# Software-pipelined vector-engine schedule in the combine stage: weighted sums, layer-norm statistics and normalisation across neighbouring tiles

A Trainium2 kernel in raw Bass, reviewed for correctness before it was run.

## The reference

~~~python
import jax, jax.numpy as jnp
from jax import lax
import numpy as np
D_MODEL = 1024
BATCH = 1
SEQ = 4096
DEPTH = 1
CHUNK = 64
N_META = 16
WINDOW = 128
WIN_CHUNKS = WINDOW // CHUNK
HEAD_DIM = 64
N_Q_HEADS = 8
N_KV_HEADS = 2
Q_PER_KV = N_Q_HEADS // N_KV_HEADS
ATTN_WIDTH = N_Q_HEADS * HEAD_DIM
KV_WIDTH = N_KV_HEADS * HEAD_DIM
CONV_WIDTH = D_MODEL // 2
CONV_K = 3
N_BRANCH = 2
N_GROUPS = 4
EXPERTS_PER_GROUP = 8
N_EXPERTS = N_GROUPS * EXPERTS_PER_GROUP
TOP_K = 2
EXPERT_HIDDEN = D_MODEL // 2
LN_EPS = 1e-5
NEG_INF = -1e30
IN_WIDTHS = (ATTN_WIDTH, KV_WIDTH, KV_WIDTH, CONV_WIDTH, CONV_WIDTH, CONV_WIDTH, N_BRANCH * D_MODEL)
IN_COLS = sum(IN_WIDTHS)
IN_SPLITS = tuple(int(c) for c in np.cumsum(IN_WIDTHS)[:-1])
kernel_name = "hybrid_swa_sink_shortconv_hiermoe_deepnorm"
def _layernorm(x, g, b):
    xf = x.astype(jnp.float32)
    mu = jnp.mean(xf, axis=-1, keepdims=True)
    var = jnp.mean(jnp.square(xf - mu), axis=-1, keepdims=True)
    y = (xf - mu) * lax.rsqrt(var + LN_EPS) * g.astype(jnp.float32) + b.astype(jnp.float32)
    return y.astype(x.dtype)
def _alibi_slopes():
    s = 2.0 ** (-8.0 * (np.arange(N_Q_HEADS) + 1) / N_Q_HEADS)
    return jnp.asarray(s, dtype=jnp.float32).reshape(N_KV_HEADS, Q_PER_KV)
def _alibi_bias(qpos, kpos, valid):
    dist = jnp.abs(qpos[:, :, None] - kpos[:, None, :]).astype(jnp.float32)
    bias = -_alibi_slopes()[:, :, None, None, None] * dist
    return jnp.where(valid[:, None, :], bias, NEG_INF)
def _sink_attend(q, k, v, bias, sinks):
    s = jnp.einsum('bnqkgd,bnskd->bkgnqs', q.astype(jnp.float32), k.astype(jnp.float32))
    s = s * (HEAD_DIM ** -0.5) + bias
    sink = sinks.astype(jnp.float32).reshape(N_KV_HEADS, Q_PER_KV)[None, :, :, None, None, None]
    sink = jnp.broadcast_to(sink, s.shape[:-1] + (1,))
    p = jax.nn.softmax(jnp.concatenate([s, sink], axis=-1), axis=-1)[..., :-1]
    o = jnp.einsum('bkgnqs,bnskd->bnqkgd', p, v.astype(jnp.float32))
    return o.astype(q.dtype)
def _window_attention(q, k, v, sinks):
    B, L, _ = q.shape
    S = L - N_META
    nc = S // CHUNK
    q = q.reshape(B, L, N_KV_HEADS, Q_PER_KV, HEAD_DIM)
    k = k.reshape(B, L, N_KV_HEADS, HEAD_DIM)
    v = v.reshape(B, L, N_KV_HEADS, HEAD_DIM)
    qm, km, vm = q[:, :N_META], k[:, :N_META], v[:, :N_META]
    mpos = jnp.arange(N_META)
    bias_m = _alibi_bias(mpos[None], mpos[None], jnp.ones((1, N_META), dtype=bool))
    o_meta = _sink_attend(qm[:, None], km[:, None], vm[:, None], bias_m, sinks)[:, 0]
    qr = q[:, N_META:].reshape(B, nc, CHUNK, N_KV_HEADS, Q_PER_KV, HEAD_DIM)
    kr = k[:, N_META:].reshape(B, nc, CHUNK, N_KV_HEADS, HEAD_DIM)
    vr = v[:, N_META:].reshape(B, nc, CHUNK, N_KV_HEADS, HEAD_DIM)
    shifts = list(range(WIN_CHUNKS - 1, 0, -1))
    def _band(t, tm):
        pad = ((0, 0), (0, 0), (0, 0), (0, 0), (0, 0))
        parts = [jnp.broadcast_to(tm[:, None], (B, nc, N_META, N_KV_HEADS, HEAD_DIM))]
        for j in shifts:
            parts.append(jnp.pad(t, ((0, 0), (j, 0)) + pad[2:])[:, :nc])
        parts.append(t)
        return jnp.concatenate(parts, axis=2)
    kb, vb = _band(kr, km), _band(vr, vm)
    cidx = jnp.arange(nc)[:, None]
    cpos = N_META + cidx * CHUNK + jnp.arange(CHUNK)[None]
    kpos = jnp.concatenate([jnp.broadcast_to(mpos[None], (nc, N_META))]
                           + [cpos - j * CHUNK for j in shifts] + [cpos], axis=1)
    valid = jnp.concatenate([jnp.ones((nc, N_META), dtype=bool)]
                            + [jnp.broadcast_to(cidx >= j, (nc, CHUNK)) for j in shifts]
                            + [jnp.ones((nc, CHUNK), dtype=bool)], axis=1)
    o_real = _sink_attend(qr, kb, vb, _alibi_bias(cpos, kpos, valid), sinks)
    return jnp.concatenate([o_meta.reshape(B, N_META, ATTN_WIDTH),
                            o_real.reshape(B, S, ATTN_WIDTH)], axis=1)
def _causal_depthwise_conv(u, w):
    return lax.conv_general_dilated(u, w[:, None, :].astype(u.dtype), window_strides=(1,),
                                    padding=[(CONV_K - 1, 0)],
                                    dimension_numbers=('NWC', 'WIO', 'NWC'),
                                    feature_group_count=u.shape[-1])
def _mixer(h, w_in, sinks, conv_w, w_attn_out, w_conv_out, w_o):
    proj = h @ w_in
    q, k, v, cb, cc, ch, gates = jnp.split(proj, IN_SPLITS, axis=-1)
    y_attn = _window_attention(q, k, v, sinks) @ w_attn_out
    y_conv = (cb * _causal_depthwise_conv(cc * ch, conv_w)) @ w_conv_out
    g = jax.nn.sigmoid(gates.astype(jnp.float32)).astype(h.dtype)
    g_attn, g_conv = jnp.split(g, N_BRANCH, axis=-1)
    return (g_attn * y_attn + g_conv * y_conv) @ w_o
def _hier_moe(h, w_rg, b_rg, w_re, b_re, w_gate, w_up, w_down):
    B, L, D = h.shape
    xt = h.reshape(-1, D)
    T = xt.shape[0]
    g_prob = jax.nn.softmax((xt @ w_rg + b_rg).astype(jnp.float32), axis=-1)
    g_top, g_idx = lax.top_k(g_prob, 1)
    e_logits = (xt @ w_re + b_re).astype(jnp.float32).reshape(T, N_GROUPS, EXPERTS_PER_GROUP)
    sel = jnp.broadcast_to(g_idx[:, :, None], (T, 1, EXPERTS_PER_GROUP))
    e_in = jnp.take_along_axis(e_logits, sel, axis=1)[:, 0]
    e_top, e_loc = lax.top_k(e_in, TOP_K)
    weight = g_top * jax.nn.softmax(e_top, axis=-1)
    eid = (g_idx * EXPERTS_PER_GROUP + e_loc).reshape(-1)
    tok = jnp.repeat(jnp.arange(T), TOP_K)
    order = jnp.argsort(eid)
    sizes = jnp.bincount(eid, length=N_EXPERTS).astype(jnp.int32)
    tok_s = tok[order]
    xs = xt[tok_s]
    a = jax.nn.silu(lax.ragged_dot(xs, w_gate, sizes)) * lax.ragged_dot(xs, w_up, sizes)
    ys = lax.ragged_dot(a, w_down, sizes) * weight.reshape(-1)[order][:, None].astype(h.dtype)
    out = jnp.zeros_like(xt).at[tok_s].add(ys)
    return out.reshape(B, L, D)
def setup_inputs(seed: int = 0) -> dict:
    key = jax.random.key(seed)
    ks = jax.random.split(key, 24)
    f32 = jnp.float32
    beta = (8.0 * DEPTH) ** -0.25
    nrm = lambda k, shape, s: jax.random.normal(k, shape, f32) * s
    D = D_MODEL
    col_scale = np.ones((IN_COLS,), np.float32)
    v0 = ATTN_WIDTH + KV_WIDTH
    col_scale[v0:v0 + KV_WIDTH] = beta
    w_in = nrm(ks[2], (DEPTH, D, IN_COLS), D ** -0.5) * jnp.asarray(col_scale)
    return {
        "x": nrm(ks[0], (BATCH, SEQ, D), 1.0),
        "meta_tokens": nrm(ks[1], (N_META, D), 1.0),
        "ln0_g": 1.0 + nrm(ks[3], (D,), 0.02),
        "ln0_b": nrm(ks[4], (D,), 0.02),
        "w_in": w_in,
        "attn_sinks": nrm(ks[5], (DEPTH, N_Q_HEADS), 1.0),
        "conv_w": nrm(ks[6], (DEPTH, CONV_K, CONV_WIDTH), CONV_K ** -0.5),
        "w_attn_out": nrm(ks[7], (DEPTH, ATTN_WIDTH, D), beta * ATTN_WIDTH ** -0.5),
        "w_conv_out": nrm(ks[8], (DEPTH, CONV_WIDTH, D), beta * CONV_WIDTH ** -0.5),
        "w_o": nrm(ks[9], (DEPTH, D, D), beta * D ** -0.5),
        "ln1_g": 1.0 + nrm(ks[10], (DEPTH, D), 0.02),
        "ln1_b": nrm(ks[11], (DEPTH, D), 0.02),
        "w_router_group": nrm(ks[12], (DEPTH, D, N_GROUPS), D ** -0.5),
        "b_router_group": nrm(ks[13], (DEPTH, N_GROUPS), 0.01),
        "w_router_expert": nrm(ks[14], (DEPTH, D, N_EXPERTS), D ** -0.5),
        "b_router_expert": nrm(ks[15], (DEPTH, N_EXPERTS), 0.01),
        "w_exp_gate": nrm(ks[16], (DEPTH, N_EXPERTS, D, EXPERT_HIDDEN), D ** -0.5),
        "w_exp_up": nrm(ks[17], (DEPTH, N_EXPERTS, D, EXPERT_HIDDEN), D ** -0.5),
        "w_exp_down": nrm(ks[18], (DEPTH, N_EXPERTS, EXPERT_HIDDEN, D), beta * EXPERT_HIDDEN ** -0.5),
        "ln2_g": 1.0 + nrm(ks[19], (DEPTH, D), 0.02),
        "ln2_b": nrm(ks[20], (DEPTH, D), 0.02),
    }
def reference(x, meta_tokens, ln0_g, ln0_b, w_in, attn_sinks, conv_w, w_attn_out, w_conv_out,
              w_o, ln1_g, ln1_b, w_router_group, b_router_group, w_router_expert,
              b_router_expert, w_exp_gate, w_exp_up, w_exp_down, ln2_g, ln2_b):
    alpha = (2.0 * DEPTH) ** 0.25
    B = x.shape[0]
    meta = jnp.broadcast_to(meta_tokens[None].astype(x.dtype), (B, N_META, D_MODEL))
    h = _layernorm(jnp.concatenate([meta, x], axis=1), ln0_g, ln0_b)
    for l in range(DEPTH):
        mix = _mixer(h, w_in[l], attn_sinks[l], conv_w[l], w_attn_out[l], w_conv_out[l], w_o[l])
        h = _layernorm(alpha * h + mix, ln1_g[l], ln1_b[l])
        ffn = _hier_moe(h, w_router_group[l], b_router_group[l], w_router_expert[l],
                        b_router_expert[l], w_exp_gate[l], w_exp_up[l], w_exp_down[l])
        h = _layernorm(alpha * h + ffn, ln2_g[l], ln2_b[l])
    return h[:, N_META:]
_drawn_inputs = setup_inputs
def setup_inputs(seed=0):
    import zlib
    import numpy as np
    out = dict(_drawn_inputs(seed))
    spreads = {}
    factors = {'meta_tokens': 64.0,
     'attn_sinks': 33.031,
     'b_router_group': 27.268,
     'b_router_expert': 22.361,
     'ln2_g': 8.065,
     'ln2_b': 8.377,
     'w_attn_out': 4.239}
    for name, (base, spread) in spreads.items():
        noise = np.random.default_rng([zlib.crc32(name.encode()), seed]).standard_normal(out[name].shape)
        drawn = base * np.exp(spread * noise) if base else spread * noise
        out[name] = __import__('jax').numpy.asarray(drawn.astype(out[name].dtype))
    for name, factor in factors.items():
        out[name] = (out[name] * factor).astype(out[name].dtype)
    return out
~~~

## The kernel before

This version passed the check below.

Parts that the change does not touch are left out, as marked.

~~~python
import concourse.bass as bass
from concourse import mybir
from contextlib import ExitStack
import math
FP32 = mybir.dt.float32
F32R = mybir.dt.float32r
I32 = mybir.dt.int32
ALU = mybir.AluOpType
ACT = mybir.ActivationFunctionType
AX = mybir.AxisListType.X
P = 128
ALPHA = 2.0 ** 0.25
LN_EPS = 1e-5
NEG_INF = -1e30
CHUNK = 64
HEAD = 64
HEADS = 8
PAIRS = HEADS // 2
TAPS = 3
TOK = 512
TILES = TOK // P
def hold(eng, sem, value):
    eng.wait_ge(sem, value)
    eng.nop(nofuse=True)
def layernorm_stats(v, rows, x, stats, moments, ln_step, step0, ln_moments):
    half = x.shape[1] // 2
    v.bn_stats(stats[0:rows, 0, :], x[:, 0:half])
    v.bn_stats(stats[0:rows, 1, :], x[:, half:2 * half]).then_inc(ln_step, 1)
    hold(v, ln_step, step0 + 1)
    v.bn_aggr(moments[0:rows, :], stats[0:rows, :, :]).then_inc(ln_moments, 1)
def rsqrt(po, rows, moments, rstd, minus_half, ln_rstd, count):
    po.tensor_scalar(rstd[0:rows, :], moments[0:rows, 1:2], LN_EPS, None, ALU.add).then_inc(ln_rstd, 1)
    po.wait_ge(ln_rstd, count + 1)
    po.tensor_tensor(rstd[0:rows, :], rstd[0:rows, :], minus_half[0:rows, :], ALU.pow).then_inc(ln_rstd, 1)
def mixer(nc, t, x, w_in, w_attn_out, w_conv_out, w_o, h1):
    D = x.shape[1]
    S = x.shape[0]
    KD = D // P
    BLOCKS = S // TOK
    AW = w_attn_out.shape[0]
    CW = w_conv_out.shape[0]
    KA, KC = AW // P, CW // P
    KVW = 128
    META = t["meta"].shape[0]
    PREV = META + CHUNK
    KEYS = PREV + P
# ... lines 47 to 62 left out
    N = len(strips)
    RAW = 5
# ... lines 65 to 68 left out
    UNITS = 2 * TILES
# ... lines 70 to 76 left out
    NOUT = len(outputs)
# ... lines 78 to 96 left out
    with ExitStack() as ctx:
        def sb(name, shape, dt=FP32):
            return ctx.enter_context(nc.sbuf_tensor(name, shape, dt))
        def sem(name):
            return ctx.enter_context(nc.semaphore(name))
# ... lines 102 to 155 left out
        banks = [ctx.enter_context(nc.psum_tensor(f"bank{i}", [P, TOK], FP32)) for i in range(8)]
# ... lines 157 to 159 left out
        with ExitStack() as c1, nc.Block() as block:
            def sem1(name):
                return c1.enter_context(nc.semaphore(name))
# ... lines 163 to 192 left out
            def _(po):
# ... lines 194 to 220 left out
                for n, (rows, xx) in enumerate(lns):
                    po.wait_ge(ln_moments, n + 1)
                    rsqrt(po, rows, moments, rstd, minus_half, ln_rstd, 2 * n)
                    po.wait_ge(ln_normed, n + 1)
                    po.tensor_tensor(xx, xx, g0[0:rows, :], ALU.mult).then_inc(ln_scaled, 1)
                    po.wait_ge(ln_scaled, n + 1)
                    po.tensor_tensor(xx, xx, b0[0:rows, :], ALU.add).then_inc(ln_done, 1)
            @block.vector
            def _(v):
# ... lines 230 to 234 left out
                for n, (rows, xx) in enumerate(lns):
                    v.wait_ge(meta_in if n == 0 else x_in, 16)
                    layernorm_stats(v, rows, xx, stats, moments, ln_step, n, ln_moments)
                    v.wait_ge(ln_moments, n + 1)
                    v.wait_ge(ln_rstd, 2 * n + 2)
                    v.tensor_scalar(xx, xx, moments[0:rows, 0:1], rstd[0:rows, 0:1], ALU.subtract, ALU.mult)\
                     .then_inc(ln_normed, 1)
# ... lines 242 to 245 left out
                    else:
                        for half in range(2):
# ... lines 248 to 250 left out
                            v.tensor_tensor(hT_lo[dst], tp[q % 2][:, :].rearrange("p (k c) -> p k c", k=4),
                                            hT_hi[dst].bitcast(FP32), ALU.subtract).then_inc(tp_taken_dve, 1)
                v.memset(h[:, :, :], 0.0)
                for n, (kind, i) in enumerate(meta_strips):
# ... lines 255 to 277 left out
            def _(pe):
                pe.wait_ge(ident_ready, 1)
                pe.wait_ge(ln_done, 1)
                for k in range(KD):
                    mm = pe.transpose(tp[0][:, k * META:(k + 1) * META], hm[:, k * P:(k + 1) * P],
                                      ident[0:META, 0:META])
                mm.then_inc(tp_ready, 1)
                for n in range(1, len(lns)):
                    pe.wait_ge(ln_done, n + 1)
                    for half in range(2):
                        q = 2 * (n - 1) + half
# ... lines 289 to 332 left out
        HX_AT = {WO0 + i: i for i in range(2 * TILES)}
        LNS = 2 * TILES
# ... lines 335 to 339 left out
        with nc.Block() as block:
            @block.sync
            def _(sp):
                with sp.Fori(0, BLOCKS) as b:
                    for s, (kind, i) in enumerate(strips):
# ... lines 345 to 347 left out
                        if s - 3 in LN1_AT:
                            i1 = LN1_AT[s - 3]
                            hold(sp, ln_done, b * LNS + i1 + 1)
                            sp.dma_start(h1[bass.ds(b * TOK + i1 * P, P), :], h[:, i1, :]).then_inc(h1_out[i1], 16)
                        if s - 8 in LN1_AT:
                            i1 = LN1_AT[s - 8]
                            hold(sp, h_copied, b * TILES + i1 + 1)
                            nxt = (b + 1) % BLOCKS
                            sp.dma_start(xs[:, i1, :], x[bass.ds(nxt * TOK + i1 * P, P), :]).then_inc(x_in[i1], 16)
                for i1 in range(TILES):
                    sp.wait_ge(ln_done, BLOCKS * LNS + i1 + 1)
                    sp.dma_start(h1[BLOCKS * TOK + i1 * P:BLOCKS * TOK + (i1 + 1) * P, :], h[:, i1, :])\
                      .then_inc(h1_out[i1], 16)
# ... lines 361 to 363 left out
            def _(po):
                def scale(n, i1, rows, gain, shift):
                    hold(po, ln_moments, n + 1)
                    rsqrt(po, P, moments, rstd, minus_half, ln_rstd, 2 * n)
                    po.wait_ge(ln_normed, n + 1)
                    po.tensor_tensor(rows[:, i1, :], rows[:, i1, :], gain[:, :], ALU.mult).then_inc(ln_scaled, 1)
                    po.wait_ge(ln_scaled, n + 1)
                    po.tensor_tensor(rows[:, i1, :], rows[:, i1, :], shift[:, :], ALU.add).then_inc(ln_done, 1)
                with po.Fori(0, BLOCKS) as b:
                    for i1 in range(TILES):
# ... lines 374 to 455 left out
            DVE_STEPS = 3 * UNITS + 1 + TILES + 2 * TILES + 4 * KC
            @block.vector
            def _(v):
                def layernorm(n, i1, rows):
                    layernorm_stats(v, P, rows[:, i1, :], stats, moments, ln_step, n, ln_moments)
                    v.wait_ge(ln_moments, n + 1)
                    v.wait_ge(ln_rstd, 2 * n + 2)
                    v.tensor_scalar(rows[:, i1, :], rows[:, i1, :], moments[:, 0:1], rstd[:, 0:1],
                                    ALU.subtract, ALU.mult).then_inc(ln_normed, 1)
                v.sem_inc(lo_ready, RAW)
                v.sem_inc(strip_done, 2)
# ... lines 467 to 470 left out
                with v.Fori(0, BLOCKS) as b:
# ... lines 472 to 476 left out
                    def split_lo(s):
                        v.wait_ge(hi_ready, b * N + s + 1)
                        v.tensor_tensor(w_lo[:, s % 2, :], raw[:, s % RAW, :], w_hi[:, s % 2, :].bitcast(FP32),
                                        ALU.subtract).then_inc(lo_ready, 1)
                    def output(s, part=0):
                        n = out_no[(s, part)]
# ... lines 483 to 493 left out
                    for s, (kind, i) in enumerate(strips):
# ... lines 495 to 502 left out
                        if n >= 4 and n % 2 == 0 and (n - 4) // 2 < TILES:
                            tt = (n - 4) // 2
                            v.wait_ge(oThi_ready, b * TILES + tt + 1)
                            v.tensor_tensor(oT_lo[:, :, tt * P:(tt + 1) * P],
                                            quad[3][:, :].rearrange("p (k c) -> p k c", k=KA),
                                            oT_hi[:, :, tt * P:(tt + 1) * P].bitcast(FP32),
                                            ALU.subtract).then_inc(oTlo_ready, 1)
                        if 0 <= n < UNITS:
                            tt, half = n // 2, n % 2
# ... lines 512 to 558 left out
                        if kind == "cb":
# ... lines 560 to 564 left out
                            v.tensor_tensor(zT_lo[:, i, :], work[3][:, 0:TOK], zT_hi[:, i, :].bitcast(FP32),
                                            ALU.subtract).then_inc(zlo_ready, 1)
                        if kind == "out":
                            taken_by_act(s - 1)
# ... lines 569 to 576 left out
                            v.tensor_tensor(mT_lo[:, i, :], work[2][:, 0:TOK], mT_hi[:, i, :].bitcast(FP32),
                                            ALU.subtract).then_inc(mlo_ready, 1)
                        if 1 <= n <= UNITS:
                            v.wait_ge(pT_ready, b * UNITS + n)
                            v.tensor_copy(pTb[0:PREV, (n - 1) % 2, :], tp[1][0:PREV, :]).then_inc(pTb_taken, 1)
                        if s in HX_AT:
# ... lines 583 to 586 left out
                            v.tensor_tensor(hT_lo[dst], tp[q % 2][:, :].rearrange("p (k c) -> p k c", k=4),
                                            hT_hi[dst].bitcast(FP32), ALU.subtract).then_inc(hx_lo, 1)
                        if kind == "wo" and i % 4 == 3:
                            half = i // 4
                            if half == 0:
                                v.wait_ge(h_copied, b * TILES + TILES)
                            for tt in range(TILES):
# ... lines 594 to 598 left out
                                v.scalar_tensor_tensor(out=part, in0=part, scalar=ALPHA, in1=quad[tt][:, :],
                                                       op0=ALU.mult, op1=ALU.add).then_inc(wo_taken, 1)
                    assert steps[0] == DVE_STEPS
                v.wait_ge(wo_taken, BLOCKS * 2 * TILES + 1)
# ... lines 603 to 605 left out
            def _(pe):
                def product(out, hi, lo, x_hi, x_lo, first, last):
                    pe.matmul(out, hi, x_hi, start=first, stop=False)
                    pe.matmul(out, hi, x_lo, start=False, stop=False)
                    return pe.matmul(out, lo, x_hi, start=False, stop=last)
                with pe.Fori(0, BLOCKS) as b:
                    pe.wait_ge(hx_lo, b * 2 * TILES + 1)
                    for s, (kind, i) in enumerate(strips):
# ... lines 614 to 688 left out
                        else:
# ... lines 690 to 693 left out
                            for part, (x_hi, x_lo, k0, ks) in enumerate(parts):
                                no = out_no[(s, part)]
                                pe.wait_ge(pj_taken[no % 2], b * (NOUT // 2) + no // 2 + 1)
                                for k in range(ks):
                                    w = slice((k0 + k) * P, (k0 + k + 1) * P)
                                    mm = product(pj[no % 2][:, :], w_hi[:, s % 2, w], w_lo[:, s % 2, w],
                                                 x_hi[:, k, :], x_lo[:, k, :], k == 0, k == ks - 1)
                                mm.then_inc(strip_done if part == len(parts) - 1 else branch_ready, 1)
                        if 1 <= n <= UNITS:
                            buf = (n - 1) % 2
# ... lines 704 to 714 left out
                        if s in HX_AT:
                            q = HX_AT[s]
                            pe.wait_ge(ln_done, b * LNS + TILES + q // 2 + 1)
                            if q >= 2:
                                pe.wait_ge(hx_lo, b * 2 * TILES + q)
# ... lines 720 to 723 left out
def route(nc, t, h1, keep):
    S, D = h1.shape[0] - TOK, h1.shape[1]
    KD = D // P
    NT = S // P
    G, E = t["w_rg"].shape[1], t["w_re"].shape[1]
    EG = E // G
    L = G + E
    slot1, slot2, weight1, weight2, slot_token, bounds, slot_tiles = keep
    MT = slot_tiles
    RING = 4
    assert NT % RING == 0
    with ExitStack() as ctx:
        def sb(name, shape, dt=FP32):
            return ctx.enter_context(nc.sbuf_tensor(name, shape, dt))
        def sem(name):
            return ctx.enter_context(nc.semaphore(name))
# ... lines 740 to 764 left out
        OH = 4
        hot_lo, hot_hi = sb("r_hot_lo", [P, OH, P]), sb("r_hot_hi", [P, OH, MT])
        tp = [ctx.enter_context(nc.psum_tensor(f"r_tp{i}", [P, TOK], FP32)) for i in range(2)]
        lg = [ctx.enter_context(nc.psum_tensor(f"r_lg{i}", [P, L], FP32)) for i in range(2)]
        ranks = [ctx.enter_context(nc.psum_tensor(f"r_rank{i}", [P, TOK], FP32)) for i in range(2)]
        totals = [ctx.enter_context(nc.psum_tensor(f"r_totals{i}", [P, TOK], FP32)) for i in range(2)]
# ... lines 771 to 782 left out
        with nc.Block() as block:
            @block.sync
            def _(sp):
# ... lines 786 to 790 left out
                with sp.Fori(0, NT // RING) as i:
                    for u in range(RING):
                        hold(sp, tpT_ready, i * 2 * RING + 2 * u + 2)
                        sp.dma_start(rows[:, u, :], h1[bass.ds(i * RING * P + TOK + u * P, P), :]).then_inc(rows_in[u], 16)
            @block.gpsimd
            def _(po):
# ... lines 797 to 832 left out
            def _(v):
# ... lines 834 to 844 left out
                with v.Fori(0, NT // RING) as i:
                    for u in range(RING):
# ... lines 847 to 850 left out
                        v.tensor_tensor(logits[:, bass.ds(i * RING + u, 1), :], lg[u % 2][:, :].unsqueeze(1),
                                        b_r[:, :].unsqueeze(1), ALU.add).then_inc(lg_taken, 1)
                v.wait_ge(lg_taken, NT + 2)
                v.wait_ge(tables, 5)
# ... lines 855 to 863 left out
                link(v.tensor_reduce(gmax[:, :], g_logits, AX, ALU.max))
                v.tensor_tensor(gdiff[:, :, :], g_logits, over(gmax[:, :], G), ALU.subtract).then_inc(gdiff_ready, 1)
                first_best(g_logits, gmax, G, group)
                v.wait_ge(gexp_ready, 1)
# ... lines 868 to 873 left out
                link(v.tensor_tensor(by_group(inside[:, :, :]), by_group(inside[:, :, :]), spread(penalty[:, :, :]),
                                     ALU.add))
                link(v.tensor_reduce(best1[:, :], inside[:, :, :], AX, ALU.max))
                first_best(inside[:, :, :], best1, E, hot1)
                link(v.scalar_tensor_tensor(out=inside[:, :, :], in0=hot1[:, :, :], scalar=3 * NEG_INF,
                                            in1=inside[:, :, :], op0=ALU.mult, op1=ALU.add))
                link(v.tensor_reduce(best2[:, :], inside[:, :, :], AX, ALU.max))
                v.tensor_tensor(gap[:, :], best2[:, :], best1[:, :], ALU.subtract).then_inc(gap_ready, 1)
                first_best(inside[:, :, :], best2, E, hot2)
                v.tensor_tensor(both[:, :, :], hot1[:, :, :], hot2[:, :, :], ALU.add).then_inc(both_ready, 1)
                v.wait_ge(gap_exp_ready, 1)
                link(v.tensor_scalar(weight1[:, :], gap_exp[:, :], 1.0, None, ALU.add))
                link(v.reciprocal(weight1[:, :], weight1[:, :]))
                link(v.tensor_tensor(weight1[:, :], weight1[:, :], gtop[:, :], ALU.mult))
                link(v.tensor_tensor(weight2[:, :], weight1[:, :], gap_exp[:, :], ALU.mult))
                v.wait_ge(counted, 1)
                half = NT // 2
                tot = lambda q: totals[q // half][:, (q % half) * E:(q % half + 1) * E]
                link(v.memset(earlier[:, 0, :], 0.0))
                for q in range(1, NT):
                    link(v.tensor_tensor(earlier[:, q, :], earlier[:, q - 1, :], tot(q - 1), ALU.add))
                link(v.tensor_tensor(total[:, :], earlier[:, NT - 1, :], tot(NT - 1), ALU.add))
                link(v.tensor_scalar(tiles_i[:, :], total[:, :], float(P - 1), None, ALU.add))
                link(v.tensor_scalar(tiles_i[:, :], tiles_i[:, :], P.bit_length() - 1, None, ALU.arith_shift_right))
                link(v.tensor_copy(tiles_f[:, :], tiles_i[:, :]))
                link(v.tensor_scalar(tiles_f[:, :], tiles_f[:, :], 1.0, None, ALU.max))
                link(v.tensor_tensor_scan(upto[:, :], ones[:, 0:E], tiles_f[:, :], 0.0, ALU.mult, ALU.add))
                link(v.tensor_tensor(first[:, :], upto[:, :], tiles_f[:, :], ALU.subtract))
                v.tensor_copy(bounds[:, 0, :], first[:, :])
                v.tensor_copy(bounds[:, 1, :], upto[:, :])
                v.tensor_scalar(bounds[:, 2, 0:E - 1], upto[:, 0:E - 1], -1.0, None, ALU.add)
                v.memset(bounds[:, 2, E - 1:E], MT)
                v.tensor_scalar(bounds[:, 3, :], upto[:, E - 1:E].to_broadcast([P, E]), -16.0, 16.0 * MT,
                                ALU.mult, ALU.add)
                link(v.tensor_scalar(first[:, :], first[:, :], float(P), None, ALU.mult))
                for q in range(2):
                    part = slice(q * half, (q + 1) * half)
                    link(v.tensor_tensor(earlier[:, part, :], earlier[:, part, :],
                                         ranks[q][:, :].rearrange("p (t e) -> p t e", e=E), ALU.add))
                link(v.tensor_tensor(earlier[:, :, :], earlier[:, :, :],
                                     first[:, :].unsqueeze(1).to_broadcast([P, NT, E]), ALU.add))
                for q, hot in enumerate((hot1, hot2)):
                    link(v.tensor_tensor(hot[:, :, :], hot[:, :, :], earlier[:, :, :], ALU.mult))
                    link(v.tensor_reduce(slot_f[:, q, :], hot[:, :, :], AX, ALU.add))
                v.tensor_copy(slot1[:, :], slot_f[:, 0, :])
                v.tensor_copy(slot2[:, :], slot_f[:, 1, :])
                link(v.tensor_copy(slot_i[:, :, :], slot_f[:, :, :]))
                flat = slot_i[:, :, :].rearrange("p k t -> p (k t)")
                link(v.tensor_scalar(in_tile_i[:, :], flat, P - 1, None, ALU.bitwise_and))
                link(v.tensor_scalar(tile_of_i[:, :], flat, P.bit_length() - 1, None, ALU.arith_shift_right))
                v.tensor_copy(in_tile[:, :], in_tile_i[:, :]).then_inc(places_ready, 1)
                v.tensor_copy(tile_of[:, :], tile_of_i[:, :]).then_inc(places_ready, 1)
                v.wait_ge(places_ready, 2)
                for j in range(2 * NT):
                    if j >= OH:
                        v.wait_ge(hots_used, j - OH + 1)
                    v.tensor_scalar(hot_lo[:, j % OH, :], count_up[:, :], in_tile[:, j:j + 1], None, ALU.is_equal)\
                     .then_inc(lo_made, 1)
                v.wait_ge(listed_up, 1)
                v.tensor_copy(slot_token[:, :], ranks[0][:, 0:MT])
            @block.tensor
            def _(pe):
                pe.wait_ge(tables, 1)
                pe.wait_ge(weights_in, 64)
                with pe.Fori(0, NT // RING) as i:
                    for u in range(RING):
                        pe.wait_ge(rows_in[u], i * 16 + 16)
# ... lines 941 to 968 left out
def experts(nc, t, h1, ys, keep):
    D = h1.shape[1]
    E, _, F = t["w_gate"].shape
    KD, KF = D // P, F // P
    slot1, slot2, weight1, weight2, slot_token, bounds, MT = keep
    GC = KD * F // D
    CH = 3 * GC
    KC = KD // GC
    def chunk(e, c):
        if c < 2 * GC:
            w, j = (t["w_gate"], c) if c < GC else (t["w_up"], c - GC)
            return w[bass.ds(e, 1), j * KC * P:(j + 1) * KC * P, :].rearrange("o (k p) n -> p (o k) n", p=P)
        j = c - 2 * GC
        return t["w_down"][bass.ds(e, 1), j * P:(j + 1) * P, :].rearrange("o p n -> p (o n)")
    with ExitStack() as ctx:
        def sb(name, shape, dt=FP32):
            return ctx.enter_context(nc.sbuf_tensor(name, shape, dt))
        def sem(name):
            return ctx.enter_context(nc.semaphore(name))
# ... lines 988 to 998 left out
        bank = [ctx.enter_context(nc.psum_tensor(f"e_bank{i}", [P, TOK], FP32)) for i in range(8)]
# ... lines 1000 to 1015 left out
        def tiles_of(eng, e):
            return [eng.value_load(bounds[0:1, q, bass.ds(e, 1)], min_val=0, max_val=top)
                    for q, top in ((0, MT - 1), (1, MT - 1), (2, MT))]
        with nc.Block() as block:
            @block.sync
            def _(sp):
# ... lines 1022 to 1028 left out
                def stores(e):
                    lo, hi, _ = tiles_of(sp, e)
                    with sp.Fori(lo, hi) as g:
                        hold(sp, y_act, g + 2)
                        hold(sp, y_dve, g + 2)
                        sp.dma_start(ys[bass.ds(g * P, P), :], y[:, :]).then_inc(y_out, 16)
                with sp.Fori(0, E - 1) as e:
                    for c in range(CH):
                        hold(sp, lo_ready, e * CH + c + 1)
                        load(e + 1, c)
                    stores(e)
                stores(E - 1)
                total = sp.value_load(bounds[0:1, 1, E - 1:E], min_val=1, max_val=MT - 1)
                hold(sp, y_out, total * 16 + 16)
            @block.gpsimd
            def _(po):
# ... lines 1045 to 1051 left out
                def gather(g):
                    hold(po, t_ready, g * 2 + 2)
                    po.tensor_copy(index[:, :], slot_token[:, bass.ds(g, 1)]).then_inc(index_set, 1)
                    hold(po, index_set, g + 1)
                    po.indirect_dma_start(out=rows[:, :], out_offset=None, in_=h1[:, :],
                                          in_offset=bass.IndirectOffsetOnAxis(ap=index[:, 0:1], axis=0))\
                      .then_inc(rows_in, 16)
                    hold(po, rows_in, g * 16 + 16)
                with po.Fori(0, total + 1) as g:
                    gather(g)
                with po.Fori(total, MT) as g:
                    po.dma_start(ys[bass.ds(g * P, P), :], filler[:, :]).then_inc(filled, 16)
                hold(po, filled, unfilled)
            @block.scalar
            def _(a):
# ... lines 1067 to 1077 left out
                evacuate(2)
                with a.Fori(0, E) as e:
                    lo, hi, swap = tiles_of(a, e)
                    a.wait_ge(up_ready, lo + 1)
# ... lines 1082 to 1084 left out
                    for c in range(2 * GC, CH):
                        split_hi(e, c)
                    with a.Fori(lo, hi) as g:
                        a.wait_ge(gate_ready, g + 1)
                        a.activation(act[:, :], gate_p[:, :], ACT.Silu).then_inc(act_ready, 1)
# ... lines 1090 to 1100 left out
            def _(v):
                def evacuate(hi_count):
                    for half in range(2):
                        v.wait_ge(t_hi, hi_count + half + 1)
                        part = slice(4 * half, 4 * half + 4)
                        v.tensor_tensor(xT_lo[:, part, :], tp[half][:, :].rearrange("p (k c) -> p k c", k=4),
                                        xT_hi[:, part, :].bitcast(FP32), ALU.subtract).then_inc(t_lo, 1)
                def split_lo(e, c):
                    v.wait_ge(hi_ready, e * CH + c + 1)
                    v.tensor_tensor(w_lo[:, c, :], raw[:, c, :], w_hi[:, c, :].bitcast(FP32), ALU.subtract)\
                     .then_inc(lo_ready, 1)
                v.sem_inc(up_ready, 1)
# ... lines 1113 to 1120 left out
                evacuate(0)
                with v.Fori(0, E) as e:
                    lo, hi, swap = tiles_of(v, e)
                    for c in range(GC, CH):
                        split_lo(e, c)
                    with v.Fori(lo, hi) as g:
                        with v.If(g == swap):
                            for c in range(GC):
# ... lines 1129 to 1134 left out
                        for j in range(KF):
                            v.wait_ge(aT_himade, g * KF + j + 1)
                            v.tensor_tensor(aT_lo[:, j, :], aT_p[j % 2][:, 0:P], aT_hi[:, j, :].bitcast(FP32),
                                            ALU.subtract).then_inc(a_ready, 1)
                        evacuate(g * 2 + 2)
                        v.wait_ge(y_ready, g * 2 + 4)
# ... lines 1141 to 1143 left out
            def _(pe):
                def product(out, hi, lo, x_hi, x_lo, first, last):
                    pe.matmul(out, hi, x_hi, start=first, stop=False)
                    pe.matmul(out, hi, x_lo, start=False, stop=False)
                    return pe.matmul(out, lo, x_hi, start=False, stop=last)
                def transposes(rows_count):
                    pe.wait_ge(rows_in, rows_count)
# ... lines 1151 to 1156 left out
                transposes(16)
                with pe.Fori(0, E) as e:
                    lo, hi, _ = tiles_of(pe, e)
                    with pe.Fori(lo, hi) as g:
                        pe.wait_ge(t_lo, g * 2 + 2)
                        pe.wait_ge(act_ready, g + 1)
# ... lines 1163 to 1189 left out
def combine(nc, t, h1, ys, out, keep):
    S, D = out.shape
    NT = S // P
    slot1, slot2, weight1, weight2, slot_token, bounds, MT = keep
    RING = 4
    with ExitStack() as ctx:
        def sb(name, shape, dt=FP32):
            return ctx.enter_context(nc.sbuf_tensor(name, shape, dt))
        def sem(name):
            return ctx.enter_context(nc.semaphore(name))
        y1, y2 = sb("c_y1", [P, RING, D]), sb("c_y2", [P, RING, D])
        h = sb("c_h", [P, RING, D])
        gain, shift = sb("c_gain", [P, D]), sb("c_bias", [P, D])
        stats, moments, rstd = sb("c_stats", [P, 2, 6]), sb("c_moments", [P, RING, 2]), sb("c_rstd", [P, RING, 1])
        minus_half = sb("c_minus_half", [P, 1])
        index = sb("c_index", [P, RING, 2], I32)
        consts_in = sem("c_consts_in")
        h_in = [sem(f"c_h_in{i}") for i in range(RING)]
        y_in = [sem(f"c_y_in{i}") for i in range(RING)]
        stored = [sem(f"c_stored{i}") for i in range(RING)]
        index_set, summed = sem("c_index_set"), sem("c_summed")
        scaled_h, sum1 = sem("c_scaled_h"), sem("c_sum1")
        ln_step, ln_moments, ln_rstd, ln_gained, ln_done = (
            sem("c_ln_step"), sem("c_ln_moments"), sem("c_ln_rstd"), sem("c_ln_gained"), sem("c_ln_done"))
        half_set = sem("c_half_set")
        with nc.Block() as block:
            @block.sync
            def _(sp):
                sp.dma_start(gain[:, :], t["ln2_g"].unsqueeze(0).to_broadcast([P, D])).then_inc(consts_in, 16)
                sp.dma_start(shift[:, :], t["ln2_b"].unsqueeze(0).to_broadcast([P, D])).then_inc(consts_in, 16)
                with sp.Fori(0, NT // RING) as i:
                    for u in range(RING):
                        hold(sp, stored[u], i * 16 + 16)
                        sp.dma_start(h[:, u, :], h1[bass.ds(i * RING * P + TOK + u * P, P), :]).then_inc(h_in[u], 16)
            @block.scalar
            def _(a):
                with a.Fori(0, NT // RING) as i:
                    for u in range(RING):
                        a.wait_ge(h_in[u], i * 16 + 16)
                        a.activation(h[:, u, :], h[:, u, :], ACT.Copy, scale=ALPHA).then_inc(scaled_h, 1)
                        if u:
                            a.wait_ge(ln_done, i * RING + u)
                            a.dma_start(out[bass.ds(i * RING * P + (u - 1) * P, P), :], h[:, u - 1, :])\
                             .then_inc(stored[u - 1], 16)
                    a.wait_ge(ln_done, i * RING + RING)
                    a.dma_start(out[bass.ds(i * RING * P + (RING - 1) * P, P), :], h[:, RING - 1, :])\
                     .then_inc(stored[RING - 1], 16)
                for u in range(RING):
                    a.wait_ge(stored[u], (NT // RING + 1) * 16)
            @block.gpsimd
            def _(po):
                def gather(i, u):
                    n = i * RING + u
                    hold(po, summed, n + 1)
                    for q, slot in enumerate((slot1, slot2)):
                        po.tensor_copy(index[:, u, q:q + 1], slot[:, bass.ds(n, 1)]).then_inc(index_set, 1)
                    hold(po, index_set, n * 2 + 2)
                    for q, y in enumerate((y1, y2)):
                        po.indirect_dma_start(out=y[:, u, :], out_offset=None, in_=ys[:, :],
                                              in_offset=bass.IndirectOffsetOnAxis(ap=index[:, u, q:q + 1], axis=0))\
                          .then_inc(y_in[u], 16)
                def deviation(i, u):
                    n = i * RING + u
                    hold(po, ln_moments, n + 1)
                    po.tensor_scalar(rstd[:, u, :], moments[:, u, 1:2], LN_EPS, None, ALU.add).then_inc(ln_rstd, 1)
                    po.wait_ge(ln_rstd, n * 2 + 1)
                    po.tensor_tensor(rstd[:, u, :], rstd[:, u, :], minus_half[:, :], ALU.pow).then_inc(ln_rstd, 1)
                po.memset(minus_half[:, :], -0.5).then_inc(half_set, 1)
                po.wait_ge(half_set, 1)
                for u in range(RING):
                    gather(0, u)
                with po.Fori(0, NT // RING - 1) as i:
                    for u in range(RING):
                        deviation(i, u)
                        gather(i + 1, u)
                for u in range(RING):
                    deviation(NT // RING - 1, u)
            @block.vector
            def _(v):
                v.sem_inc(summed, RING)
                for u in range(RING):
                    v.sem_inc(stored[u], 16)
                v.wait_ge(consts_in, 32)
                with v.Fori(0, NT // RING) as i:
                    for u in range(RING):
                        n = i * RING + u
                        v.wait_ge(scaled_h, n + 1)
                        v.wait_ge(y_in[u], i * 32 + 32)
                        tile = bass.ds(n, 1)
                        v.scalar_tensor_tensor(out=h[:, u, :], in0=y1[:, u, :], scalar=weight1[:, tile],
                                               in1=h[:, u, :], op0=ALU.mult, op1=ALU.add).then_inc(sum1, 1)
                        v.wait_ge(sum1, n + 1)
                        v.scalar_tensor_tensor(out=h[:, u, :], in0=y2[:, u, :], scalar=weight2[:, tile],
                                               in1=h[:, u, :], op0=ALU.mult, op1=ALU.add).then_inc(summed, 1)
                        v.wait_ge(summed, n + RING + 1)
                        layernorm_stats(v, P, h[:, u, :], stats, moments[:, u, :], ln_step, n, ln_moments)
                        v.wait_ge(ln_moments, n + 1)
                        v.scalar_tensor_tensor(out=h[:, u, :], in0=h[:, u, :], scalar=moments[:, u, 0:1],
                                               in1=gain[:, :], op0=ALU.subtract, op1=ALU.mult).then_inc(ln_gained, 1)
                        v.wait_ge(ln_gained, n + 1)
                        v.wait_ge(ln_rstd, n * 2 + 2)
                        v.scalar_tensor_tensor(out=h[:, u, :], in0=h[:, u, :], scalar=rstd[:, u, 0:1],
                                               in1=shift[:, :], op0=ALU.mult, op1=ALU.add).then_inc(ln_done, 1)
def encoder_block(nc, x, meta_tokens, ln0_g, ln0_b, w_in, attn_sinks, conv_w, w_attn_out, w_conv_out, w_o,
                  ln1_g, ln1_b, w_router_group, b_router_group, w_router_expert, b_router_expert,
                  w_exp_gate, w_exp_up, w_exp_down, ln2_g, ln2_b, out):
    x2, out2 = x[0], out[0]
    S, D = x2.shape
    E = w_router_expert.shape[2]
    NT = S // P
    slot_tiles = 2 * NT + E + 1
    slot_tiles += slot_tiles % 2
    t = dict(meta=meta_tokens, ln0_g=ln0_g, ln0_b=ln0_b, ln1_g=ln1_g[0], ln1_b=ln1_b[0], ln2_g=ln2_g[0],
             ln2_b=ln2_b[0], sinks=attn_sinks[0], conv_w=conv_w[0], w_rg=w_router_group[0],
             b_rg=b_router_group[0], w_re=w_router_expert[0], b_re=b_router_expert[0],
             w_gate=w_exp_gate[0], w_up=w_exp_up[0], w_down=w_exp_down[0])
    h1 = nc.dram_tensor("h1_rows", [TOK + S, D], FP32).ap()
    ys = nc.dram_tensor("expert_rows", [slot_tiles * P, D], FP32).ap()
    mixer(nc, t, x2, w_in[0], w_attn_out[0], w_conv_out[0], w_o[0], h1)
    with ExitStack() as ctx:
        def sb(name, shape, dt=FP32):
            return ctx.enter_context(nc.sbuf_tensor(name, shape, dt))
        keep = (sb("slot1", [P, NT], I32), sb("slot2", [P, NT], I32), sb("weight1", [P, NT]),
                sb("weight2", [P, NT]), sb("slot_token", [P, slot_tiles], I32), sb("bounds", [P, 4, E], I32),
                slot_tiles)
        route(nc, t, h1, keep)
        experts(nc, t, h1, ys, keep)
        combine(nc, t, h1, ys, out2, keep)
_INS = ["x", "meta_tokens", "ln0_g", "ln0_b", "w_in", "attn_sinks", "conv_w", "w_attn_out", "w_conv_out", "w_o",
        "ln1_g", "ln1_b", "w_router_group", "b_router_group", "w_router_expert", "b_router_expert",
        "w_exp_gate", "w_exp_up", "w_exp_down", "ln2_g", "ln2_b"]
def kernel(**inputs):
    import numpy as _np
    import concourse.bacc as _bacc
    from concourse import mybir as _mybir
    from concourse.bass_utils import run_bass_kernel_spmd as _run
    nc = _bacc.Bacc("TRN2", target_bir_lowering=False, num_devices=1)
    arrays, args = {}, []
    for name in _INS:
        a = _np.ascontiguousarray(inputs[name])
        arrays[f"in_{name}_dram"] = a
        args.append(nc.dram_tensor(f"in_{name}_dram", a.shape, _mybir.dt.from_np(a.dtype), kind="ExternalInput").ap())
    shape = arrays["in_x_dram"].shape
    args.append(nc.dram_tensor("out_0_dram", shape, _mybir.dt.float32, kind="ExternalOutput").ap())
    encoder_block(nc, *args)
    r = _run(nc, [arrays], core_ids=[0])
    return r.results[0]["out_0_dram"]
~~~

## The change

The vector engine's part of `combine` was one serial chain per tile: two weighted sums, statistics, aggregation, gain and shift, with a semaphore wait between most steps. The change interleaves tile `n` with tile `n + 1`, so that the next tile's `sum1`, `sum2` and `bn_stats` fill the gaps in which the current tile waits for its own last result or for GpSimd's `rstd`. A prologue starts tile 0. The loop then runs `NT // RING - 1` trips, and the final ring is unrolled so that its last tile has no successor.

~~~diff
--- before.py
+++ after.py
@@ -1269,28 +1269,46 @@
                 v.sem_inc(summed, RING)
                 for u in range(RING):
                     v.sem_inc(stored[u], 16)
                 v.wait_ge(consts_in, 32)
-                with v.Fori(0, NT // RING) as i:
+                def sum1_of(n, i, u):
+                    v.wait_ge(scaled_h, n + 1)
+                    v.wait_ge(y_in[u], i * 32 + 32)
+                    v.scalar_tensor_tensor(out=h[:, u, :], in0=y1[:, u, :], scalar=weight1[:, bass.ds(n, 1)],
+                                           in1=h[:, u, :], op0=ALU.mult, op1=ALU.add).then_inc(sum1, 1)
+                def sum2_of(n, i, u):
+                    v.wait_ge(sum1, n + 1)
+                    v.scalar_tensor_tensor(out=h[:, u, :], in0=y2[:, u, :], scalar=weight2[:, bass.ds(n, 1)],
+                                           in1=h[:, u, :], op0=ALU.mult, op1=ALU.add).then_inc(summed, 1)
+                def stats_of(n, i, u):
+                    v.wait_ge(summed, n + RING + 1)
+                    v.bn_stats(stats[:, 0, :], h[:, u, 0:D // 2])
+                    v.bn_stats(stats[:, 1, :], h[:, u, D // 2:D]).then_inc(ln_step, 1)
+                def tile(i, u, last):
+                    n = i * RING + u
+                    after = None if last else (n + 1, i + (u + 1) // RING, (u + 1) % RING)
+                    if after:
+                        sum1_of(*after)
+                    hold(v, ln_step, n + 1)
+                    v.bn_aggr(moments[:, u, :], stats[:, :, :]).then_inc(ln_moments, 1)
+                    if after:
+                        sum2_of(*after)
+                    v.wait_ge(ln_moments, n + 1)
+                    v.scalar_tensor_tensor(out=h[:, u, :], in0=h[:, u, :], scalar=moments[:, u, 0:1],
+                                           in1=gain[:, :], op0=ALU.subtract, op1=ALU.mult).then_inc(ln_gained, 1)
+                    if after:
+                        stats_of(*after)
+                    v.wait_ge(ln_gained, n + 1)
+                    v.wait_ge(ln_rstd, n * 2 + 2)
+                    v.scalar_tensor_tensor(out=h[:, u, :], in0=h[:, u, :], scalar=rstd[:, u, 0:1],
+                                           in1=shift[:, :], op0=ALU.mult, op1=ALU.add).then_inc(ln_done, 1)
+                for step_of in (sum1_of, sum2_of, stats_of):
+                    step_of(0, 0, 0)
+                with v.Fori(0, NT // RING - 1) as i:
                     for u in range(RING):
-                        n = i * RING + u
-                        v.wait_ge(scaled_h, n + 1)
-                        v.wait_ge(y_in[u], i * 32 + 32)
-                        tile = bass.ds(n, 1)
-                        v.scalar_tensor_tensor(out=h[:, u, :], in0=y1[:, u, :], scalar=weight1[:, tile],
-                                               in1=h[:, u, :], op0=ALU.mult, op1=ALU.add).then_inc(sum1, 1)
-                        v.wait_ge(sum1, n + 1)
-                        v.scalar_tensor_tensor(out=h[:, u, :], in0=y2[:, u, :], scalar=weight2[:, tile],
-                                               in1=h[:, u, :], op0=ALU.mult, op1=ALU.add).then_inc(summed, 1)
-                        v.wait_ge(summed, n + RING + 1)
-                        layernorm_stats(v, P, h[:, u, :], stats, moments[:, u, :], ln_step, n, ln_moments)
-                        v.wait_ge(ln_moments, n + 1)
-                        v.scalar_tensor_tensor(out=h[:, u, :], in0=h[:, u, :], scalar=moments[:, u, 0:1],
-                                               in1=gain[:, :], op0=ALU.subtract, op1=ALU.mult).then_inc(ln_gained, 1)
-                        v.wait_ge(ln_gained, n + 1)
-                        v.wait_ge(ln_rstd, n * 2 + 2)
-                        v.scalar_tensor_tensor(out=h[:, u, :], in0=h[:, u, :], scalar=rstd[:, u, 0:1],
-                                               in1=shift[:, :], op0=ALU.mult, op1=ALU.add).then_inc(ln_done, 1)
+                        tile(i, u, last=False)
+                for u in range(RING):
+                    tile(NT // RING - 1, u, last=(u == RING - 1))
 def encoder_block(nc, x, meta_tokens, ln0_g, ln0_b, w_in, attn_sinks, conv_w, w_attn_out, w_conv_out, w_o,
                   ln1_g, ln1_b, w_router_group, b_router_group, w_router_expert, b_router_expert,
                   w_exp_gate, w_exp_up, w_exp_down, ln2_g, ln2_b, out):
     x2, out2 = x[0], out[0]
~~~

## The check

The check is the build for the chip, then a run in the instruction-level simulator with its race detector on. The run must end, and the outputs must be finite and agree with the reference within bounds. The ways it can end:

A. it passes
B. a data race: two accesses to the same memory (SBUF, PSUM or DRAM) that nothing orders, a PSUM bank conflict among them
C. a semaphore race: a wait that different increments can meet, or an increment or clear that is not ordered with a wait and can change what the wait sees
D. deadlock or hang: instructions wait on each other for ever, whether the build finds the cycle, the simulator stops, or the run times out
E. NaN or inf turns up in an output or on the way
F. wrong values: finite, but they differ from the reference by more than the check allows
G. a read of memory that was never written or still holds another tile's data, or an access out of bounds
H. the build refuses the kernel: no space, an operand or instruction that the hardware rules do not allow, or a check of the builder such as low-precision accumulation
I. the chip stops the program with an error

## The review, before the run

With S = 4096, NT = 32 and RING = 4. Only the vector program of `combine` changes; the sync, scalar and GpSimd programs stay as they were. The main risk is that the vector engine now needs tile `n + 1` before it finishes tile `n`.

**Scalar handshake (least trusted).** `tile(i, u, last)` begins with `sum1_of(*after)`, which does `v.wait_ge(scaled_h, n + 1)` for the successor. Tile `n` therefore needs `scaled_h >= n + 2` before its own `bn_aggr`, gain step and `ln_done`.

The scalar program scales tile `u` and then, for `u > 0`, waits `a.wait_ge(ln_done, i * RING + u)` and stores slot `u - 1`. After the four slots it executes `a.wait_ge(ln_done, i * RING + RING)` before the next trip can scale slot 0. Within a ring it therefore runs one tile ahead. At the ring's end it does not. Trace from zero:

- Scalar scales 0 and 1 (`scaled_h` = 2) and waits for `ln_done >= 1`. Vector tile 0 needs `scaled_h >= 2`, which is met, and `ln_done` becomes 1.
- Scalar stores 0, scales 2 (`scaled_h` = 3) and waits for `ln_done >= 2`. Vector tile 1 needs 3, which is met, and `ln_done` becomes 2.
- Scalar stores 1, scales 3 (`scaled_h` = 4) and waits for `ln_done >= 3`. Vector tile 2 needs 4, which is met, and `ln_done` becomes 3.
- Scalar stores 2, leaves the `u` loop and waits for `ln_done >= 4`.
- Vector tile 3 has `after = (4, 1, 0)` and waits for `scaled_h >= 5`. Only the scalar activation of tile 4 can supply that, and it sits behind the wait for `ln_done >= 4`. Tile 3's `ln_done` increment sits behind the vector wait.

Nothing breaks this cycle. The vector block pre-increments only `summed` and `stored`, not `scaled_h` or `ln_done`. GpSimd is stuck in `deviation(0, 3)` on `ln_moments >= 4`, because `bn_aggr` of tile 3 also follows the blocked wait. Sync is stuck on `stored[3] >= 32`. The old order needed only `scaled_h >= n + 1` for tile `n`, so the ring-end wait was harmless there.

**Load and gather for tile 4.** Neither is the obstacle. `stored[0]` reaches 32 after tile 0's store, so its `h` row loads. `gather(1, 0)` needs `summed >= 5`, which tile 0's `sum2` gives.

**`stats`, single buffer.** `bn_stats` of `n + 1` overwrites what `bn_aggr` of `n` read. The `v.wait_ge(ln_moments, n + 1)` ahead of the gain step also precedes `stats_of(*after)`, so this is safe.

**`moments` and `rstd`, ring of 4.** The vector waits `ln_rstd, n * 2 + 2` before moving on, so GpSimd has read `moments[:, u, :]` long before tile `n + 4`. Safe.

**`h`.** The gain step on `h[:, u, :]` follows the bn_stats reads through `ln_step` and `ln_moments`. The successor's sums touch another slot, after scalar's `scaled_h`. Stores wait for `ln_done`, and reloads wait for `stored`. Safe.

**`y1`, `y2`.** Regathers hold on `summed`, which `sum2` increments after waiting for `sum1`, so both reads are done. The `y_in[u]` wait of `i * 32 + 32` is the full count of both gathers. Safe.

**Semaphore sources.** `sum1`, `summed`, `ln_step`, `ln_moments`, `ln_gained` and `ln_done` are incremented only by the vector engine. `scaled_h` has only scalar, and `ln_rstd` only GpSimd. No ambiguous wait found.

**Trip counts.** Tile 0 in the prologue, 7 × 4 loop tiles and 4 unrolled tiles give 32 gain and shift steps, with one sum of each kind per tile. The successor index at `u = 3` is `(n + 1, i + 1, 0)`, which is correct.

**Shapes and numerics.** The `bn_stats` halves of 512, the operands and the arithmetic order match the old code. No new allocation and no PSUM use.

The program should stop in the first ring, on tile 3, before any wrong value could be compared.

Chances: A 2%, B 1%, C 1%, D 94%, E 0.5%, F 0.5%, G 0.5%, H 0.5%, I 0%.

Forecast: D.

## The result

The version deadlocked.

~~~text
DeadlockException: Deadlock detected!
simulate(): machine quiescent with 5 timeline(s) still parked — deadlock:
  core 0 I-6208: parked on SemWait { wait: SyncWait { sync_type: semaphore, id: 245, ant_name: Some("c_stored3"), wait_mode: sem_ge_reg, wait_value: None, wait_reg: Some("SP_tmp_6174") }, receive_overhead_ns: 0 }
  core 0 I-6456: parked on SemWait { wait: SyncWait { sync_type: semaphore, id: 251, ant_name: Some("c_ln_moments"), wait_mode: sem_ge_reg, wait_value: None, wait_reg: Some("Pool_tmp_6453") }, receive_overhead_ns: 8 }
  core 0 I-6730: parked on SemWait { wait: SyncWait { sync_type: semaphore, id: 97, ant_name: Some("barrier_Pool_Activation_PE_DVE_SP_release"), wait_mode: sem_ge_imm, wait_value: Some(1), wait_reg: None }, receive_overhead_ns: 12 }
  core 0 I-6873: parked on SemWait { wait: SyncWait { sync_type: semaphore, id: 254, ant_name: Some("c_ln_done"), wait_mode: sem_ge_reg, wait_value: None, wait_reg: Some("Activation_tmp_6269") }, receive_overhead_ns: 4 }
  core 0 I-6896: parked on SemWait { wait: SyncWait { sync_type: semaphore, id: 248, ant_name: Some("c_scaled_h"), wait_mode: sem_ge_reg, wait_value: None, wait_reg: Some("DVE_tmp_6629") }, receive_overhead_ns: 11 }
  Core 0: DVE waits for ACT, ACT waits for DVE.
  The program has branches, so an instruction said to be still to come may never run.
  Core 0: DVE is stuck at I-6896 (FusedRegOps, just before kernel.py:1276): c_scaled_h (Sem248) is 4 and must be >= 5. ACT I-6230 (Activation, kernel.py:1229) adds 1 on each pass of its loop, and ACT is stuck in that loop at I-6873; 3 more instructions would add to it.
  Core 0: ACT is stuck at I-6873 (FusedRegOps, just before kernel.py:1235): c_ln_done (Sem254) is 3 and must be >= 4. DVE I-6568 (TensorScalarPtr, kernel.py:1302) adds 1 on each pass of its loop, and DVE is stuck in that loop at I-6896; 7 more instructions would add to it.
  Core 0: PE is stuck at I-6730 (EventSemaphore): barrier_Pool_Activation_PE_DVE_SP_release (Sem97) is 0 and must be >= 1. PL I-6737 (EventSemaphore) would add 4, but comes 33 instructions after I-6456, where PL is stuck.
  Core 0: PL is stuck at I-6456 (EventSemaphore, just before kernel.py:1254): c_ln_moments (Sem251) is 3 and must be >= 4. DVE I-6550 (BNStatsAggregate, kernel.py:1292) adds 1 on each pass of its loop, and DVE is stuck in that loop at I-6896; 7 more instructions would add to it.
[cut]
~~~

## The repair

A later version passed the same check. Against the failing version:

~~~diff
--- before.py
+++ after.py
@@ -1211,37 +1211,43 @@
         scaled_h, sum1 = sem("c_scaled_h"), sem("c_sum1")
         ln_step, ln_moments, ln_rstd, ln_gained, ln_done = (
             sem("c_ln_step"), sem("c_ln_moments"), sem("c_ln_rstd"), sem("c_ln_gained"), sem("c_ln_done"))
         half_set = sem("c_half_set")
         with nc.Block() as block:
             @block.sync
             def _(sp):
                 sp.dma_start(gain[:, :], t["ln2_g"].unsqueeze(0).to_broadcast([P, D])).then_inc(consts_in, 16)
                 sp.dma_start(shift[:, :], t["ln2_b"].unsqueeze(0).to_broadcast([P, D])).then_inc(consts_in, 16)
-                with sp.Fori(0, NT // RING) as i:
-                    for u in range(RING):
-                        hold(sp, stored[u], i * 16 + 16)
-                        sp.dma_start(h[:, u, :], h1[bass.ds(i * RING * P + TOK + u * P, P), :]).then_inc(h_in[u], 16)
+                def load(i, u):
+                    hold(sp, stored[u], i * 16 + 16)
+                    sp.dma_start(h[:, u, :], h1[bass.ds(i * RING * P + TOK + u * P, P), :]).then_inc(h_in[u], 16)
+                def store(i, u):
+                    hold(sp, ln_done, i * RING + u + 1)
+                    sp.dma_start(out[bass.ds(i * RING * P + u * P, P), :], h[:, u, :]).then_inc(stored[u], 16)
+                for u in range(RING - 1):
+                    load(0, u)
+                with sp.Fori(0, NT // RING - 1) as i:
+                    load(i, RING - 1)
+                    for u in range(RING - 1):
+                        store(i, u)
+                        load(i + 1, u)
+                    store(i, RING - 1)
+                load(NT // RING - 1, RING - 1)
+                for u in range(RING):
+                    store(NT // RING - 1, u)
+                for u in range(RING):
+                    sp.wait_ge(stored[u], (NT // RING + 1) * 16)
             @block.scalar
             def _(a):
                 with a.Fori(0, NT // RING) as i:
                     for u in range(RING):
                         a.wait_ge(h_in[u], i * 16 + 16)
                         a.activation(h[:, u, :], h[:, u, :], ACT.Copy, scale=ALPHA).then_inc(scaled_h, 1)
-                        if u:
-                            a.wait_ge(ln_done, i * RING + u)
-                            a.dma_start(out[bass.ds(i * RING * P + (u - 1) * P, P), :], h[:, u - 1, :])\
-                             .then_inc(stored[u - 1], 16)
-                    a.wait_ge(ln_done, i * RING + RING)
-                    a.dma_start(out[bass.ds(i * RING * P + (RING - 1) * P, P), :], h[:, RING - 1, :])\
-                     .then_inc(stored[RING - 1], 16)
-                for u in range(RING):
-                    a.wait_ge(stored[u], (NT // RING + 1) * 16)
             @block.gpsimd
             def _(po):
                 def gather(i, u):
                     n = i * RING + u
                     hold(po, summed, n + 1)
                     for q, slot in enumerate((slot1, slot2)):
                         po.tensor_copy(index[:, u, q:q + 1], slot[:, bass.ds(n, 1)]).then_inc(index_set, 1)
                     hold(po, index_set, n * 2 + 2)
                     for q, y in enumerate((y1, y2)):
~~~

## Which parts matter

Each of these was run through the same check:

- only the part of the repair at lines 1220 to 1223 (from `with sp.Fori(0, NT // RING) as i:`) of the failing version: failed with a data race ("RaceCondition: Single-core race (core 0) / WRITE(out_0_dram) without proper synchronization with prior op WRITE(out_0_dram) that updates c_stored0 to 32, but this WRITE only waited on c_stored0 >= 16. Both are SDMA packets (numbered per (queue, engine) ring, over the whole run, in the order their producers registered them): prior is packets on HWDGE queue of Activation (qActDynamicHW) engines 0,1,2,3,4,5,6,7,8,9,10,11,12,13,14,15 (#0 on engine 0); current is packets on HWDGE queue of SP (qSPDynamicHW) engines 0,1,2,3,4,5,6,7,8,9,10,11,12,13,14,15 (#1092 ")
- only the part of the repair at lines 1230 to 1238 (from `if u:`) of the failing version: deadlocked, as before

## Why

**Cause.** The fault is a wait cycle between the vector and scalar programs of `combine`, at the end of a ring of `RING` = 4 tiles. Two lines form it.

- **Scalar.** After the four slots of a trip comes `a.wait_ge(ln_done, i * RING + RING)`. The store of slot 3 follows it, and only then does the next trip scale slot 0, which raises `scaled_h`.
- **Vector.** `tile` first calls `sum1_of(*after)`, whose first line for the successor is `v.wait_ge(scaled_h, n + 1)`. The `ln_done` increment of the current tile is the last instruction of `tile`.

**Order of events.** In trip 0 the scalar engine scales tiles 0 to 3, so `scaled_h` is 4. Tiles 0, 1 and 2 need `scaled_h` of 2, 3 and 4, and they bring `ln_done` to 3.

The scalar engine then reaches its ring-end wait, which needs `ln_done` >= 4. Tile 3 has `after = (4, 1, 0)`, so the vector engine waits for `scaled_h` >= 5 ahead of tile 3's `ln_done`. The scalar instruction that would make `scaled_h` 5 comes after the ring-end wait. Each engine waits for something placed behind the other's wait.

The message prints these values: `c_scaled_h (Sem248) is 4 and must be >= 5` and `c_ln_done (Sem254) is 3 and must be >= 4`. The scalar stop, just before line 1235, is the ring-end wait.

The other parked engines follow from this cycle:

- GpSimd needs `ln_moments` >= 4, and tile 3's `bn_aggr` comes after the blocked vector wait.
- Sync is parked on `c_stored3`. By the code its target is 32, and the store that would raise it follows the ring-end wait.
- PE is at a barrier that GpSimd would release later.

The former vector order asked for tile 4's `scaled_h` only after tile 3's `ln_done`, so the same scalar wait did no harm there.

**Repair.** The step that breaks this cycle removes both `ln_done` waits and the stores from the scalar program. Scalar then waits only for `h_in[u]` before each activation.

Sync takes over the stores, and its order matters: `load(i + 1, u)` follows `store(i, u)` directly. For tile 4, `load(1, 0)` needs only tile 0's store, which needs `ln_done` >= 1, and it comes before `store(0, 3)`. Tile 4 can therefore be loaded and scaled while tile 3 still waits. The cycle is cured, and no check is weakened: stores still wait for `ln_done`, and loads still wait for `stored`.

**The parts.** The two runs show that neither part is enough alone.

- With only the sync part, the scalar stores remain. Both queues then write the output, and the checker stops on `WRITE(out_0_dram)` against `WRITE(out_0_dram)`. That run does not show whether the deadlock would have followed. By the code, the scalar ring-end wait is still there.
- With only the scalar deletion, the run deadlocks. By the code the reason differs from the first deadlock: nothing stores, so `stored[u]` stays at its initial 16 and sync's second-ring loads wait for 32 for ever. That run's message is not printed, so this reason is read from the code.

The final `sp.wait_ge(stored[u], ...)` lines are the scalar engine's closing waits moved with the stores. They do not act on the cycle.

A smaller repair is plausible, but not run. It keeps the stores on scalar and moves the last slot's wait and store to after the next trip's first activation, with the first and last trips handled apart. Whether the interleaved vector order saves time is not shown.

## On a chip

It would hang a chip too, because the cycle follows from semaphore counts and program order alone, with no dependence on timing. This rests on the code and on the Trainium skill's "Debugging Trainium Hangs", which lists an unsatisfiable set of semaphore waits as a cause of kernel hangs; no run on a chip is shown.

## The review in hindsight

The review forecast D and named the cycle that the tool reported. The step that decided it was to carry the lookahead across the ring boundary in the unchanged scalar program: "Vector tile 3 has `after = (4, 1, 0)` and waits for `scaled_h >= 5`. Only the scalar activation of tile 4 can supply that, and it sits behind the wait for `ln_done >= 4`."

Tracing tiles 0 to 2 alone would have shown every wait met, since within a ring scalar runs one tile ahead. The review went on to the wait after the `u` loop, where that lead disappears.

It also checked that no pre-increment feeds `scaled_h` or `ln_done`, and it placed the GpSimd and sync stalls where the tool found them. The evidence shows no real flaw in the argument.

## What to carry to other kernels

When one engine's program is changed to work on tile `n + 1` before it finishes tile `n`, check that every unchanged engine feeding it can also run a tile ahead, and count this across the loop's back edge as well as inside the unrolled body. A wait at the end of a trip for all of that trip's results removes the lead. When stores move to another queue to fix this, move them whole and place each next load behind the completion wait on its own slot's store but ahead of the later slots' stores: here the new stores without the deletion raced on the output, and the deletion without the new stores deadlocked.
